# A change to a kernel

A Trainium2 kernel in raw Bass. Each change is traced through the code before it is run; then its result is given, and at the end why.

## The inputs

From the reference program:

~~~python
D_MODEL = 1024
BATCH = 1
SEQ = 256
DEPTH = 1
GRID_W = 64
CTX_LEN = 256
D_MIX = D_MODEL
CONV_CH = D_MIX // 2
CONV_WIDTH = 31
N_HEADS = 8
HEAD_DIM = (D_MIX - CONV_CH) // N_HEADS
ATTN_W = N_HEADS * HEAD_DIM
NA_ROWS = 8
NA_COLS = 16
QB_W = 16
KB_W = 32
N_EXPERTS = 16
D_EXPERT = 2048
EC_FACTOR = 2
N_MOD = 6
EPS = 1e-6
NEG_INF = -1e30
W_IN_COLS = 2 * CONV_CH + 3 * ATTN_W
DEPTH_2 = 2
CHUNK = 64
Q_BLOCK = 128
N_A_LAYERS = DEPTH_2 // 2
N_B_LAYERS = DEPTH_2 - N_A_LAYERS
NEG = -1e30
A_HEADS = 16
A_HEAD_DIM = D_MODEL // A_HEADS
IDX_HEADS = 8
IDX_DIM = 64
TOPK_MAX = 256
A_IN_COLS = A_HEADS * A_HEAD_DIM + 2 * A_HEAD_DIM + IDX_HEADS * IDX_DIM + IDX_DIM + IDX_HEADS
N_BUCKETS = 32
MAX_DISTANCE = 128
B_HEADS = 16
QK_NOPE = 64
QK_ROPE = 32
QK_DIM = QK_NOPE + QK_ROPE
V_DIM = 64
KV_LORA = 256
Q_LORA = 384
ROPE_THETA = 10000.0
D_FF = 4 * D_MODEL
_drawn_inputs = setup_inputs
def setup_inputs(seed=0):
    out = dict(first_inputs(seed))
    for name, value in second_inputs(seed + 1).items():
        if name != "x":
            out[name + "_2"] = value
    return out
def setup_inputs(seed=0):
    import zlib
    import numpy as np
    out = dict(_drawn_inputs(seed))
    spreads = {}
    factors = {'norm_mix_g': 3.491,
     'conv_b': 2.843,
     'conv_ln_g': 3.9,
     'conv_ln_b': 3.824,
     'rpb': 5.154,
     'norm_ffn_g': 2.805,
     'a_q_norm_2': 8.0,
     'a_k_norm_2': 8.0,
     'kv_norm_2': 8.0,
     'kv_lora_norm_2': 8.0,
     'k_norm_2': 8.0,
     'b_attn_norm_2': 8.0,
     'b_q_lora_norm_2': 8.0,
     'b_q_norm_2': 8.0}
    for name, (base, spread) in spreads.items():
        noise = np.random.default_rng([zlib.crc32(name.encode()), seed]).standard_normal(out[name].shape)
        drawn = base * np.exp(spread * noise) if base else spread * noise
        out[name] = jnp.asarray(drawn.astype(out[name].dtype))
    for name, factor in factors.items():
        out[name] = (out[name] * factor).astype(out[name].dtype)
    return out
~~~

## The kernel

This version passes the check below. Parts that the changes do not touch are left out, as marked.

~~~python
from contextlib import ExitStack
import numpy as np
import concourse.bass as bass
from concourse import mybir
F32 = mybir.dt.float32
F32R = mybir.dt.float32r
ALU = mybir.AluOpType
ACT = mybir.ActivationFunctionType
AX = mybir.AxisListType.X
P = 128
T = 256
NT = T // P
D = 1024
KD = D // P
EPS = 1e-6
NEG = -1e30
TAKEN = -3e38
GRID_W = 64
# ... lines 19 to 21 left out
NA_HEADS = 8
NA_ROWS, NA_COLS = 8, 16
HD = 64
# ... lines 25 to 30 left out
HEADS = 16
IDX_HEADS = 8
N_TOP = T // 4
A_COLS = 1736
A_K, A_V, A_QI, A_KI, A_WI = 1024, 1088, 1152, 1664, 1728
N_BUCKETS = 32
REL = 2 * T - 1
QK_NOPE, QK_ROPE, QK_DIM = 64, 32, 96
# ... lines 39 to 41 left out
SLOT = 4096
# ... lines 43 to 46 left out
C_ID, C_TRI, C_ONE, C_IOTA, C_COL, C_CHK, C_COS, C_SIN, C_REV, C_CHR, C_END = (
    0, 128, 256, 384, 416, 480, 608, 672, 736, 864, 992)
V_C, V_CC, V_MIX, V_FFN, V_A, V_KV, V_B, V_MLP = 0, 8, 16, 24, 32, 40, 48, 56
V_CB, V_LG, V_LB, V_KVL, V_QL, V_AQ, V_AK, V_KN, V_QN, V_END = 72, 76, 80, 84, 86, 89, 90, 91, 92, 93
# ... lines 51 to 59 left out
    first = np.clip(qc - NA_COLS // 2, 0, GRID_W - NA_COLS)
# ... lines 61 to 83 left out
        self.fills, self.signals, self.at, self.last, self.marks = [0] * 8, [0] * 8, {}, 7, {}
    def add(self, name, chunk=None, among=range(8)):
# ... lines 86 to 88 left out
        self.last = b
        self.signals[b] += chunk is None
        self.at[name] = (b, self.fills[b], self.signals[b], chunk)
        self.fills[b] += 1
    def mark(self, name):
        self.marks[name] = list(self.fills)
    def bank(self, name):
        return self.at[name][0]
    def filled(self, name):
        b, _, n, chunk = self.at[name]
        return (self.full[b], n) if chunk is None else (self.chunk_used, chunk + 1)
    def fill_sem(self, name):
        return self.full[self.at[name][0]]
    def drain_sem(self, name):
        return self.free[self.at[name][0]]
    def wait_free(self, eng, name):
        b, n, _, _ = self.at[name]
        if n:
            eng.wait_ge(self.free[b], n)
    def wait_all_free(self, eng, mark, among=range(8)):
        for b, n in enumerate(self.marks[mark]):
            if n and b in among:
                eng.wait_ge(self.free[b], n)
class Link:
    def __init__(self, eng, sem):
        self.eng, self.sem, self.n, self.turn = eng, sem, 0, 0
# ... lines 115 to 122 left out
def two_blocks(nc, I, out, rel_scratch):
    ctx = ExitStack()
    with ctx:
        def sb(name, shape, dtype=F32, scope=ctx):
            return scope.enter_context(nc.sbuf_tensor(name, shape, dtype))
        sems = {}
        def sem(name):
            if name not in sems:
                sems[name] = ctx.enter_context(nc.semaphore(name))
            return sems[name]
        REGIONS = {"ring": [SLOTS, SLOT], "xn": [NT, D], "feat": [4096], "big": [6144], "mid": [4096], "low": [4096],
# ... lines 134 to 136 left out
        ring_r, xn_r, feat_r, big_r, mid_r, low_r, prob_r = (sb(n + "_parts", [P] + w, F32R) for n, w in REGIONS.items())
# ... lines 138 to 140 left out
        vT = sb("vT", [P, V_END])
# ... lines 142 to 152 left out
        bank = [ctx.enter_context(nc.psum_tensor(f"bank{b}", [P, 512], F32)) for b in range(8)]
        def cut(region, at, *shape):
            n = int(np.prod(shape))
            v = region[:, at:at + n]
            if len(shape) == 2:
                v = v.rearrange("p (a b) -> p a b", a=shape[0])
            if len(shape) == 3:
                v = v.rearrange("p (a b c) -> p a b c", a=shape[0], b=shape[1])
            return v
# ... lines 162 to 165 left out
        ident, tri, ones, reverse, chkmask_r = (con[:, c:c + P] for c in (C_ID, C_TRI, C_ONE, C_REV, C_CHR))
        iota, colmask, chkmask = con[:, C_IOTA:C_IOTA + CAP], con[:, C_COL:C_COL + GRID_W], con[:, C_CHK:C_CHK + P]
        eps, warm = stat(1), stat(1)
# ... lines 169 to 174 left out
        bias = cut(big, 0, NT, NA_HEADS, T)
# ... lines 176 to 181 left out
        xnf = xn[:, :, :].rearrange("p t d -> p (t d)")
# ... lines 183 to 186 left out
        pexp = [browf[:, 512 * i:512 * i + 512] for i in range(3)]
        pT = [cut(prob, 512 * i, 4, P) for i in range(4)]
# ... lines 189 to 194 left out
        def parts(region, at, *shape):
            n = int(np.prod(shape))
            return tuple(cut(region, at + i * n, *shape) for i in range(2))
# ... lines 198 to 205 stand in the diff
        score, work = browf[:, 1024:1280], browf[:, 1280:1536]
        hkv, hb = parts(feat_r, 0, KD, T), parts(mid_r, 0, KD, T)
        ckr, dq = cut(xnf, 0, NT, KV_LORA + QK_ROPE), cut(xnf, 576, NT, Q_LORA)
        ckvT, dqT = parts(low_r, 0, 2, T), parts(low_r, 1024, 3, T)
        kv = cut(mid, 0, NT, HEADS, 2 * HD)
        K3, Q3 = cut(big, 0, NT, HEADS, QK_DIM), cut(big, 3072, NT, HEADS, QK_DIM)
# ... lines 212 to 217 stand in the diff
            return w[:, a:b].rearrange("(k p) n -> p k n", p=P)
        w_mod, w_in, w_out = I["w_mod"][0], I["w_in"][0], I["w_out"][0]
        chunks = []
        def chunk(src):
# ... lines 222 to 237 left out
        FIRST_SPLIT = len(chunks)
        A_CUTS = [(1024, 1536), (1536, A_COLS), (0, 512), (512, 1024)]
        pa_c = [chunk(cols(I["a_w_in_2"][0], a, b)) for a, b in A_CUTS]
        wo2 = [chunk(cols(I["a_w_o_2"][0], 512 * n, 512 * (n + 1))) for n in range(2)]
        first_mlp = [len(chunks)]
# ... lines 243 to 246 left out
        wo3 = [chunk(cols(I["b_w_o_2"][0], 512 * n, 512 * (n + 1))) for n in range(2)]
# ... lines 248 to 278 left out
        def split_no(n):
            return early_split.index(n) if n < FIRST_EXP else len(early_split) + n - FIRST_SPLIT
# ... lines 281 to 285 left out
        def loaded(n, width):
            return place(n)[:, 0:width]
        def high(n, width):
            return ring_r[:, high_slot(n), 0:width]
        def low_part(n, width):
            return big_r[:, 0:width] if n == proj["k"] else ring_r[:, slot(n), 0:width]
        def split_as(n, k, width):
            return tuple(v(n, k * width).rearrange("p (k n) -> p k n", k=k) for v in (high, low_part))
        def width_of(n):
            return SLOT if chunks[n] is None else chunks[n].shape[1] * chunks[n].shape[2]
        slot_full = [sem(f"slot_full{s}") for s in range(SLOTS + len(extra))]
        chunk_used = sem("chunk_used")
        banks = Banks([sem(f"bank_full{b}") for b in range(8)], [sem(f"bank_free{b}") for b in range(8)], chunk_used)
        def group(*names, chunk=None, among=range(8)):
            for i, name in enumerate(names):
                banks.add(name, chunk if i == len(names) - 1 else None, among)
# ... lines 302 to 315 left out
        N_AT = 16
        MODS_AT = (2, 5, 8, 11)
        def attention_groups(pre, n, among=range(8), beside={}):
# ... lines 319 to 341 left out
        group(*(f"x2T{i}" for i in range(4)), "lg", "ab2", "affT", "mkT", "pos", among=range(4))
        banks.mark("experts")
# ... lines 344 to 354 stand in the diff
        group(*(f"bT{i}" for i in range(4)), among=range(6))
        group("ckr0", "ckr1", chunk=dkv_c)
        group("dq0", "dq1", chunk=dq_c)
        group("ckvT")
        group(*(f"ukv{t}{n}" for t in range(NT) for n in range(4)), chunk=ukv_c)
        group("dqT0", "dqT1")
# ... lines 361 to 367 stand in the diff
        def index_group(g):
            if g < 2:
# ... lines 370 to 400 stand in the diff
        def bk(name):
            return bank[banks.bank(name)]
# ... lines 403 to 410 left out
        top8 = stat(8)
        aff, mk, posm = (stat(NT * N_EXP).rearrange("p (t e) -> p t e", t=NT) for _ in range(3))
        lg_m, lg_s, lg_r = stat(NT), stat(NT), stat(NT)
        hs = [stat(NT * HEADS) for _ in range(3)]
        wis = stat(NT * IDX_HEADS).rearrange("p (t h) -> p t h", t=NT)
        at_m, at_s, at_r = (stat(8).rearrange("p (b h) -> p b h", b=4) for _ in range(3))
# ... lines 417 to 467 left out
        def _(pool):
# ... lines 469 to 473 left out
            def weights_low(n):
                width = width_of(n)
                pool.wait_ge(sem("w_high"), split_no(n) + 1)
                pool.tensor_tensor(low_part(n, width), loaded(n, width), high(n, width).bitcast(F32), ALU.subtract)\
                    .then_inc(sem("w_low_in"), 1)
# ... lines 479 to 488 left out
                pool.wait_ge(sem("w_high" if half else "a_high"), 1)
# ... lines 490 to 499 left out
            pool.dma_start(gfin, gf.to_broadcast([P, D])).then_inc(sem("ld_gfin"), 16)
            pool.wait_ge(sem("xf"), NT)
# ... lines 502 to 516 stand in the diff
            def rows(v, src, r):
# ... lines 518 to 558 left out
            act.wait_ge(sem("eps"), 1)
# ... lines 560 to 563 left out
            def weights_high(n, b=0):
                width = width_of(n)
                full, count = loads(n)
                act.wait_ge(full, b * (16 * 6 // RAW) + count)
                if last_user(n, high_slot(n)):
                    act.wait_ge(chunk_used, b * 6 + last_user(n, high_slot(n)))
                act.activation(high(n, width), loaded(n, width), ACT.Copy).then_inc(sem("w_high"), 1)
# ... lines 571 to 583 left out
                    .then_inc(sem("w_high" if half else "a_high"), 1)
# ... lines 585 to 613 left out
            def attend(pre, step, out, signal, last_exp=None):
                def exp(i):
                    _, n, heads = step(i)
                    act.wait_ge(sem(pre + "_max"), i + 1)
                    for h in range(heads):
                        last = act.activation(pexp[i % 3][:, h * n:(h + 1) * n], bk(f"{pre}S{i}")[:, h * n:(h + 1) * n],
                                              ACT.Exp, bias=at_m[:, i % 4, h:h + 1], accum_out=at_s[:, i % 4, h:h + 1])
                    last.then_inc(banks.drain_sem(f"{pre}S{i}"), 1)
                def output(i):
                    dst, src = out(i)
                    act.wait_ge(*banks.filled(f"{pre}O{i}"))
                    act.activation(dst, src, ACT.Copy).then_inc(signal(i), 1)
                exp(0)
                for i in range(N_AT):
# ... lines 628 to 631 left out
                    _, n, heads = step(i)
                    n = heads * n // P
                    act.wait_ge(*banks.filled(f"{pre}T{i}"))
                    act.activation(pT[i % 4][:, 0:n, :], bk(f"{pre}T{i}")[:, 0:n * P].rearrange("p (a b) -> p a b", a=n),
                                   ACT.Copy).then_inc(banks.drain_sem(f"{pre}T{i}"), 1)
# ... lines 637 to 642 stand in the diff
                    .then_inc(sem("ln_sd"), 1)
            attend("na", local_step, na_out, lambda i: banks.drain_sem(f"naO{i}"), conv_deviation)
            for i in range(2):
                act.wait_ge(*banks.filled(f"yT{i}"))
                for m in (2 * i, 2 * i + 1):
                    last = act.activation(mixT[:, m, :], bk(f"yT{i}")[:, (m % 2) * T:(m % 2 + 1) * T], ACT.Silu,
                                          bias=vT[:, V_LB + m:V_LB + m + 1], scale=vT[:, V_LG + m:V_LG + m + 1])
# ... lines 650 to 709 left out
            def project_out(i):
                a, b = A_CUTS[i]
                act.wait_ge(*banks.filled(f"pa{i}1"))
                act.activation(pa[:, 1, a:b], bk(f"pa{i}1")[:, 0:b - a], ACT.Copy).then_inc(banks.drain_sem(f"pa{i}1"), 1)
            def head_rms(name, n, scale, count):
# ... lines 715 to 738 stand in the diff
            mlp_units(0)
# ... lines 740 to 789 left out
            def heads_out(name, dst, v, pairs):
                for i in pairs:
                    act.wait_ge(*banks.filled(f"{name}{i}"))
                    act.activation(dst[0:QK_DIM, 2 * i:2 * i + 2, :],
                                   bk(f"{name}{i}")[0:QK_DIM, :].rearrange("p (a b) -> p a b", a=2), ACT.Copy,
# ... lines 795 to 802 stand in the diff
            mlp_units(1)
        @block.tensor
        def _(pe):
            def need(n, turn=0):
                full, count = loads(n)
# ... lines 808 to 810 left out
            def end(ins, name):
                ins.then_inc(chunk_used if banks.at[name][3] is not None else banks.fill_sem(name), 1)
# ... lines 813 to 824 left out
            def token_major(name, hT, w, n0, width):
# ... lines 826 to 829 left out
                end(last, name)
# ... lines 831 to 838 stand in the diff
                return pe.matmul(out, a[0], b[0], start=False, stop=stop, skip_group_check=True)
# ... lines 840 to 924 left out
            def attend(pre, step, scores, outputs, between=None):
                def score_group(i):
                    banks.wait_free(pe, f"{pre}S{i}")
                    _, n, heads = step(i)
                    for h in range(heads):
                        q, k = scores(i, h)
                        last = pe.matmul(bk(f"{pre}S{i}")[:, h * n:(h + 1) * n], q, k, start=True, stop=True)
                    end(last, f"{pre}S{i}")
                score_group(0)
                score_group(1)
                for i in range(N_AT + 1):
# ... lines 936 to 944 left out
                    if i:
                        pe.wait_ge(*drained(f"{pre}T{i - 1}"))
                        banks.wait_free(pe, f"{pre}O{i - 1}")
# ... lines 948 to 953 stand in the diff
# ... lines 954 to 1082 left out
            with pe.Fori(1, N_EXP) as e:
# ... lines 1084 to 1096 stand in the diff
            turn_tokens(pa[:, :, A_QI:A_KI], "qiT", 2, reverse)
            banks.wait_free(pe, "wi")
# ... lines 1099 to 1102 left out
            pe.wait_ge(sem("dup"), 1)
# ... lines 1104 to 1110 left out
            for g in range(6):
                t, n, heads = index_group(g)
                banks.wait_free(pe, f"ix{g}")
                for j, h in enumerate(heads):
                    p0 = HD * (h % 2)
# ... lines 1116 to 1127 stand in the diff
                    pe.wait_ge(sem("q_normed"), i // 2 + 1)
                banks.wait_free(pe, f"q2T{i}")
                for k in (2 * i, 2 * i + 1):
                    for t in range(NT):
                        c = (k % 2) * T + t * P
# ... lines 1133 to 1153 stand in the diff
                    n = mlp_chunk(layer, c, False)
# ... lines 1155 to 1221 left out
            for name, src, ready in (("k3T", K3, "k3"), ("q3T", Q3, "q3")):
                for i in range(8):
                    pe.wait_ge(sem(ready), 1 + (name == "q3T" and i >= 4))
                    banks.wait_free(pe, f"{name}{i}")
                    for j in range(2):
                        for t in range(NT):
# ... lines 1228 to 1249 stand in the diff
            mlp(1)
        @block.vector
        def _(dve):
            link = Link(dve, sem("dve_order"))
            def split(ap, a):
                return ap.rearrange("p (a b) -> p a b", a=a)
            def normed(name, dst, src, width, t):
                _, rs, rr = norms[name]
# ... lines 1258 to 1278 left out
            def weights_low(n, turn=0, part=0, of=1):
                width = width_of(n)
                cs = slice(width * part // of, width * (part + 1) // of)
                if part == 0:
                    dve.wait_ge(sem("w_high"), split_no(n) + 1 + turn)
                last = dve.tensor_tensor(low_part(n, width)[:, cs], loaded(n, width)[:, cs], high(n, width)[:, cs].bitcast(F32),
                                         ALU.subtract)
                if part == of - 1:
                    last.then_inc(sem("w_low"), 1)
            dve.memset(eps, EPS).then_inc(sem("eps"), 1)
# ... lines 1289 to 1291 left out
            dve.tensor_copy(vT[:, 0:V_MIX], bk("cvec")[:, 0:V_MIX]).then_inc(banks.drain_sem("cvec"), 1)
# ... lines 1293 to 1298 stand in the diff
            for t in range(NT):
                normed("rx", xn, x, D, t).then_inc(sem("rx_xn"), 1)
# ... lines 1301 to 1402 left out
            def attend(pre, step, add_biases, out=None, between=None):
                def maxima(i):
                    _, n, heads = step(i)
                    s = split(bk(f"{pre}S{i}")[:, 0:heads * n], heads)
                    dve.wait_ge(*banks.filled(f"{pre}S{i}"))
                    add_biases(i, s)
                    dve.tensor_reduce(at_m[:, i % 4, 0:heads], s, AX, ALU.max, negate=True).then_inc(sem(pre + "_max"), 1)
# ... lines 1410 to 1419 left out
                    dve.wait_ge(sem(pre + "_hi"), i + 1)
# ... lines 1421 to 1430 left out
                        between(i)
# ... lines 1432 to 1437 stand in the diff
                if i == TURN1 + 1:
# ... lines 1439 to 1487 left out
            for v in range(2):
                dve.tensor_copy(AB2[:, v, :].rearrange("p (i k) -> p k i", k=2),
                                bk("ab2")[:, 8 * v:8 * v + 8].rearrange("p (k i) -> p k i", k=2))\
# ... lines 1491 to 1499 stand in the diff
            dve.wait_ge(*banks.filled("affT"))
# ... lines 1501 to 1558 left out
            def project_out(i):
                a, b = A_CUTS[i]
                dve.wait_ge(*banks.filled(f"pa{i}0"))
# ... lines 1562 to 1583 stand in the diff
            last.then_inc(sem("dup"), 1)
            plain("qiT", qiT, 2)
            dve.wait_ge(*banks.filled("wi"))
            dve.tensor_scalar(wis, split(bk("wi")[:, 0:NT * IDX_HEADS], NT), IDX_HEADS ** -0.5, None, ALU.mult)\
                .then_inc(banks.drain_sem("wi"), 1)
            dve.wait_ge(*drained("wi"))
# ... lines 1590 to 1633 stand in the diff
                        dve.wait_ge(*banks.filled(f"{name}{t}{n}"))
# ... lines 1635 to 1754 left out
            for part in range(2):
# ... lines 1756 to 1769 left out
                def heads(v, n):
# ... lines 1771 to 1774 left out
                dve.tensor_tensor(qr, qr, rot, ALU.add).then_inc(sem("q3"), 1)
            for i in range(4, 8):
                dve.wait_ge(*banks.filled(f"q3T{i}"))
# ... lines 1778 to 1789 stand in the diff
        "w_out", "norm_ffn_g", "w_router", "w_gate", "w_up", "w_down", "norm_final_g", "rel_bias_2", "a_attn_norm_2",
# ... lines 1791 to 1811 left out
~~~

## The check

Each version is built for the chip and then run in the instruction-level simulator with its race detector on. The run must end, and the outputs must be finite and agree with the reference within bounds. A version can fail by a data race, a semaphore race, a deadlock, NaN or inf, wrong values, a read of memory that it has not written, or a refusal by the build. The simulator fills memory that was never written with NaN and refuses most reads of bytes that still belong to an earlier tile.

## Change 1, to the kernel above

~~~diff
--- before.py
+++ after.py
@@ -198,8 +198,9 @@
         hA2 = parts(feat_r, 0, KD, T)
         hx = [parts(feat_r, 0, KD, T), (cut(low_r, 0, KD, T), cut(mid_r, 2048, KD, T))]
         strips = cut(big, 0, HEADS, 384)
-        bias0 = cut(xnf, 0, HEADS, P)
-        pa, selm = cut(mid, 0, NT, A_COLS), cut(mid, 3472, NT, T)
+        ident_r = xn_r[:, 0, 0:P]
+        squares = cut(prob, 0, 2, NT, 512)
+        pa, selm, selm_r = cut(mid, 0, NT, A_COLS), cut(mid, 3472, NT, T), cut(mid_r, 3472, NT, T)
         qT2, qiT, kT2, kiT = cut(low, 0, KD, T), cut(low, 2048, 4, T), low[:, 3072:3328], low[:, 3328:3584]
         kdup, kidup = cut(low, 3584, NT, P), cut(low, 3840, NT, P)
         rel2 = [browf[:, 512 * i:512 * (i + 1)] for i in range(2)]
@@ -212,6 +213,7 @@
         q_squares, k_squares = cut(browf, 0, NT, HEADS // 2, QK_DIM), cut(prob, 0, NT * HEADS, QK_NOPE)
         kT3, qT3 = cut(low, 0, HEADS, T), cut(feat, 0, HEADS, T)
         boT = parts(big_r, 0, KD, T)
+        bo = cut(xnf, 0, NT, D)
         uT = [parts(prob_r, 0, 4, T), parts(big_r, 4096, 4, T), parts(xn_r[:, :, :].rearrange("p t d -> p (t d)"), 0, 4, T)]
         relu_sb = [browf[:, 512 * i:512 * (i + 1)] for i in range(2)]
         def cols(w, a, b):
@@ -344,11 +346,28 @@
         group(*(f"hT{i}" for i in range(4)), among=range(6))
         for i in range(2):
             group(f"pa{i}0", f"pa{i}1", chunk=pa_c[i])
-        group("qiT0", "qiT1", "wi", "kkT", "ix0", "ix1", "ix2", "ix3", "ix4", "ix5")
-        for i in range(2, 4):
-            group(f"pa{i}0", f"pa{i}1", chunk=pa_c[i])
-        group(*(f"q2T{i}" for i in range(4)))
-        attention_groups("sa", N_AT)
+        banks.mark("score")
+        SCORE = bank[7]
+        unscored = range(7)
+        group("pa20", among=unscored)
+        held_back = banks.bank("pa20")
+        group("qiT0", "qiT1", "wi", "kkT", "ix0", "ix1", "ix2", "ix3", "ix4", "ix5",
+              among=[b for b in unscored if b != held_back])
+        group("pa21", chunk=pa_c[2], among=unscored)
+        group("pa30", "pa31", chunk=pa_c[3], among=unscored)
+        group(*(f"q2T{i}" for i in range(4)), among=unscored)
+        def pair_groups(pre):
+            group(f"{pre}S0", f"{pre}S1")
+            for i in range(N_AT + 2):
+                if i + 2 < N_AT:
+                    group(f"{pre}S{i + 2}")
+                if i < N_AT:
+                    group(f"{pre}T{i}")
+                if 0 < i <= N_AT:
+                    group(f"{pre}O{i - 1}")
+                if i >= 3 and i % 2:
+                    group(f"{pre}X{(i - 3) // 2}")
+        pair_groups("sa")
         out_groups("ao", wo2)
         group(*(f"m0T{i}" for i in range(4)))
         banks.mark("mlp0")
@@ -361,7 +380,7 @@
         for n in range(2):
             group(*(f"uq{t}{2 * n + m}" for t in range(NT) for m in range(2)), chunk=uq_c[n])
         group(*(f"k3T{i}" for i in range(8)), *(f"q3T{i}" for i in range(8)))
-        attention_groups("la", N_AT)
+        pair_groups("la")
         out_groups("bo", wo3)
         group(*(f"m1T{i}" for i in range(4)))
         banks.mark("mlp1")
@@ -370,31 +389,26 @@
                 return 0, P, range(g, IDX_HEADS, 2)
             first = 4 * ((g - 2) // 2) + g % 2
             return 1, T, (first, first + 2)
-        def sparse_heads(i):
+        def pair_heads(i):
             first = 4 * (i % 8 // 2) + i % 2
             return slice(first, first + 3, 2)
+        def head_at(i, h):
+            return pair_heads(i).start + 2 * h
+        def pair_rows(j):
+            return slice(2 * (j % 4), 2 * (j % 4) + 2), slice(P * (j // 4), P * (j // 4 + 1))
         in_parts = [f"{g}{i}" for g, n in (("hT", 4), ("m0T", 4), ("bT", 4), ("bTq", 4)) for i in range(n)]
         in_parts += ["ckvT", "dqT0", "dqT1"] + [f"m1T{i}" for i in range(4)]
+        pool_split = [pa_c[3]] + wo2 + first_mlp[0:1] + wo3 + first_mlp[1:2]
         def hi_out(name):
             return sem("hi_out"), in_parts.index(name) + 1
         def local_step(i):
             return i // 8, 2 * T, 1
         def tile_step(i):
             return i // 8, P * (i // 8 + 1), 2
-        def pair_step(i):
-            return i % 2, P * (i % 2 + 1), 2
         def na_out(i):
             t, h = i // 8, i % 8
             p0 = HD * (h % 2)
             return (mixT[p0:p0 + HD, 4 + h // 2, t * P:(t + 1) * P][:, ::-1], bk(f"naO{i}")[p0:p0 + HD, 0:P])
-        def sa_out(i, part):
-            t, first = i // 8, sparse_heads(i).start
-            p0 = HD * (first % 2)
-            return (hA2[part][p0:p0 + HD, first // 2:first // 2 + 2, t * P:(t + 1) * P][:, :, ::-1],
-                    bk(f"saO{i}")[p0:p0 + HD, 0:T].rearrange("p (a b) -> p a b", a=2))
-        def la_out(i, part):
-            t = i % 2
-            return boT[part][:, i // 2, t * P:(t + 1) * P], bk(f"laO{i}")[:, 0:P]
         def drained(name):
             b, n, _, _ = banks.at[name]
             return banks.free[b], n + 1
@@ -502,15 +516,33 @@
             pool.wait_ge(sem("rel_saved"), 16)
             pool.dma_start(strips, bass.AP(rel_scratch.tensor, 0, [[1, P], [REL, HEADS], [1, 384]]))\
                 .then_inc(sem("ld_strips"), 16)
-            pool.wait_ge(sem("ld_strips"), 16)
-            for t in range(NT):
-                n = P * (t + 1)
-                pool.wait_ge(sem("selected"), t + 1)
-                b = strips[:, :, 0:n] if t else bias0
-                pool.tensor_tensor(b, strips[:, :, P * (1 - t):P * (1 - t) + n],
-                                   selm[:, t, 0:n].unsqueeze(1).to_broadcast([P, HEADS, n]), ALU.add).then_inc(sem("sa_bias"), 1)
-                if t == 0:
-                    pool.wait_ge(sem("sa_bias"), 1)
+            def split_low(n):
+                width = width_of(n) // 4
+                pool.wait_ge(sem("w_high"), split_no(n) + 1)
+                for part in range(4):
+                    cs = slice(width * part, width * (part + 1))
+                    last = pool.tensor_tensor(low_part(n, 4 * width)[:, cs], loaded(n, 4 * width)[:, cs],
+                                              high(n, 4 * width)[:, cs].bitcast(F32), ALU.subtract)
+                last.then_inc(sem("w_low_pool"), 1)
+            def heads_scaled(i):
+                at, n = A_CUTS[i][0], NT * HEADS // 2
+                pool.wait_ge(sem("q_scale"), i - 1)
+                for t in range(NT):
+                    h3 = pa[:, t, at:at + 512].rearrange("p (h d) -> p h d", d=HD)
+                    r = hs[2][:, n * (i - 2) + t * 8:n * (i - 2) + (t + 1) * 8]
+                    last = pool.tensor_tensor(h3, h3, r.unsqueeze(2).to_broadcast([P, 8, HD]), ALU.mult)
+                last.then_inc(sem("q_normed"), 1)
+            pool.wait_ge(sem("dup"), 1)
+            split_low(pa_c[3])
+            heads_scaled(2)
+            heads_scaled(3)
+            split_low(wo2[0])
+            split_low(wo2[1])
+            split_low(first_mlp[0])
+            pool.wait_ge(sem("q3"), 2)
+            split_low(wo3[0])
+            split_low(wo3[1])
+            split_low(first_mlp[1])
         @block.scalar
         def _(act):
             link = Link(act, sem("act_order"))
@@ -637,6 +669,41 @@
                     if i:
                         output(i - 1)
                 output(N_AT - 1)
+            def attend_pairs(pre, token_out, parts_out):
+                def exp(i):
+                    _, n, heads = tile_step(i)
+                    act.wait_ge(sem(pre + "_max"), i + 1)
+                    for h in range(heads):
+                        last = act.activation(pexp[i % 3][:, h * n:(h + 1) * n], bk(f"{pre}S{i}")[:, h * n:(h + 1) * n],
+                                              ACT.Exp, bias=at_m[:, i % 4, h:h + 1], accum_out=at_s[:, i % 4, h:h + 1])
+                    last.then_inc(banks.drain_sem(f"{pre}S{i}"), 1)
+                def output(i):
+                    act.wait_ge(*banks.filled(f"{pre}O{i}"))
+                    act.wait_ge(sem(pre + "_scale"), i + 1)
+                    for h in range(2):
+                        c = HD * head_at(i, h)
+                        last = act.activation(token_out[:, i // 8, c:c + HD], bk(f"{pre}O{i}")[:, HD * h:HD * (h + 1)], ACT.Copy,
+                                              scale=at_r[:, i % 4, h:h + 1])
+                    last.then_inc(banks.drain_sem(f"{pre}O{i}"), 1)
+                def high_out(j):
+                    rows, tokens = pair_rows(j)
+                    act.wait_ge(*banks.filled(f"{pre}X{j}"))
+                    act.activation(parts_out[0][:, rows, tokens],
+                                   bk(f"{pre}X{j}")[:, 0:T].rearrange("p (a b) -> p a b", a=2), ACT.Copy).then_inc(sem(pre + "_hi"), 1)
+                exp(0)
+                for i in range(N_AT):
+                    if i + 1 < N_AT:
+                        exp(i + 1)
+                    n = tile_step(i)[1] * 2 // P
+                    act.wait_ge(*banks.filled(f"{pre}T{i}"))
+                    act.activation(pT[i % 4][:, 0:n, :], bk(f"{pre}T{i}")[:, 0:n * P].rearrange("p (a b) -> p a b", a=n),
+                                   ACT.Copy).then_inc(banks.drain_sem(f"{pre}T{i}"), 1)
+                    if i:
+                        output(i - 1)
+                    if i >= 3 and i % 2:
+                        high_out((i - 3) // 2)
+                output(N_AT - 1)
+                high_out(7)
             def conv_deviation():
                 act.wait_ge(sem("ln_var"), 1)
                 act.activation(ln_sd, ln_mv.rearrange("p (t a) -> p t a", t=2)[:, :, 1], ACT.Sqrt, bias=eps)\
@@ -715,24 +782,42 @@
                 act.wait_ge(sem(name + "_ss"), count)
                 act.activation(hs[1][:, 0:n], hs[0][:, 0:n], ACT.Sqrt, bias=eps, scale=scale)\
                     .then_inc(sem(name + "_root"), 1)
+            def query_squares(i):
+                at = A_CUTS[i][0]
+                for t in range(NT):
+                    act.wait_ge(*banks.filled(f"pa{i}{t}"))
+                    act.activation(pa[:, t, at:at + 512], bk(f"pa{i}{t}")[:, :], ACT.Copy)
+                    act.activation(squares[:, i - 2, t, :], bk(f"pa{i}{t}")[:, :], ACT.Square)\
+                        .then_inc(banks.drain_sem(f"pa{i}{t}"), 1)
+            def query_root(i):
+                act.wait_ge(sem("q_ss"), i - 1)
+                n = NT * HEADS // 2
+                cs = slice(n * (i - 2), n * (i - 1))
+                act.activation(hs[1][:, cs], hs[0][:, cs], ACT.Sqrt, bias=eps, scale=1.0 / HD).then_inc(sem("q_root"), 1)
             project_out(0)
             project_out(1)
             head_rms("qk", NT, 1.0 / HD, 1)
+            act.activation(ident_r, ident, ACT.Copy).then_inc(sem("ident_r"), 1)
             weights_high(pa_c[3])
             for g in range(6):
+                if g == 4:
+                    query_squares(2)
                 act.wait_ge(*banks.filled(f"ix{g}"))
                 if g >= 2:
                     act.wait_ge(sem("ix_used"), g - 1)
                 act.activation(rel2[g % 2], bk(f"ix{g}")[:, :], ACT.Relu, scale=HD ** -0.5)\
                     .then_inc(banks.drain_sem(f"ix{g}"), 1)
-            for i in (2, 3):
-                if i == 2:
-                    weights_high(wo2[0])
-                project_out(i)
-                head_rms("qk", 16, 1.0 / HD, i)
+            query_root(2)
+            query_squares(3)
+            weights_high(wo2[0])
+            query_root(3)
             weights_high(wo2[1])
+            for i in range(4):
+                act.wait_ge(*banks.filled(f"q2T{i}"))
+                act.activation(qT2[:, 2 * i:2 * i + 2, :], bk(f"q2T{i}")[:, :].rearrange("p (a b) -> p a b", a=2), ACT.Copy,
+                               scale=vT[:, V_AQ:V_AQ + 1]).then_inc(banks.drain_sem(f"q2T{i}"), 1)
+            attend_pairs("sa", pa, hA2)
             weights_high(first_mlp[0])
-            attend("sa", tile_step, lambda i: sa_out(i, 0), lambda i: sem("sa_hi"))
             warm_root()
             rms("rm0", x, xn, D, residual_done("ao"))
             parts_high("m0T", hA2, v=V_MLP)
@@ -795,8 +880,8 @@
                                    scale=vT[0:QK_DIM, v:v + 1]).then_inc(banks.drain_sem(f"{name}{i}"), 1)
             heads_out("k3T", kT3, V_KN, range(8))
             heads_out("q3T", qT3, V_QN, range(4))
+            attend_pairs("la", bo, boT)
             weights_high(first_mlp[1])
-            attend("la", pair_step, lambda i: la_out(i, 0), lambda i: sem("la_hi"))
             warm_root()
             rms("rm1", x, xn, D, residual_done("bo"))
             parts_high("m1T", hA2, v=V_MLP + KD)
@@ -831,8 +916,10 @@
             def need_split(n, turn=0):
                 if n < FIRST_EXP:
                     pe.wait_ge(sem("w_low_in"), split_no(n) + 1)
+                elif n in pool_split:
+                    pe.wait_ge(sem("w_low_pool"), pool_split.index(n) + 1)
                 else:
-                    pe.wait_ge(sem("w_low"), n - FIRST_SPLIT + 1 + turn)
+                    pe.wait_ge(sem("w_low"), n - FIRST_SPLIT + 1 + turn - sum(m < n for m in pool_split))
             def split_product(out, a, b, start, stop):
                 pe.matmul(out, a[1], b[0], start=start, stop=False, skip_group_check=True)
                 pe.matmul(out, a[0], b[1], start=False, stop=False, skip_group_check=True)
@@ -948,6 +1035,42 @@
                         end(outputs(i - 1), f"{pre}O{i - 1}")
                     if between:
                         between(i)
+            def attend_pairs(pre, scores, outputs, token_out, order):
+                def score_group(i):
+                    banks.wait_free(pe, f"{pre}S{i}")
+                    scores(i)
+                def turn_out(j):
+                    rows, tokens = pair_rows(j)
+                    t = j // 4
+                    pe.wait_ge(*drained(f"{pre}O{8 * t + rows.stop - 1}"))
+                    banks.wait_free(pe, f"{pre}X{j}")
+                    for a in range(2):
+                        k = rows.start + a
+                        last = pe.transpose(bk(f"{pre}X{j}")[:, a * P:(a + 1) * P], token_out[:, t, k * P:(k + 1) * P], order)
+                    end(last, f"{pre}X{j}")
+                score_group(0)
+                score_group(1)
+                for i in range(N_AT + 2):
+                    if i + 2 < N_AT:
+                        score_group(i + 2)
+                    if i < N_AT:
+                        n = tile_step(i)[1]
+                        pe.wait_ge(*drained(f"{pre}S{i}"))
+                        banks.wait_free(pe, f"{pre}T{i}")
+                        for b in range(2 * n // P):
+                            last = pe.transpose(bk(f"{pre}T{i}")[:, b * P:(b + 1) * P], pexp[i % 3][:, b * P:(b + 1) * P], ident)
+                        end(last, f"{pre}T{i}")
+                    if 0 < i <= N_AT:
+                        pe.wait_ge(*drained(f"{pre}T{i - 1}"))
+                        banks.wait_free(pe, f"{pre}O{i - 1}")
+                        nb = tile_step(i - 1)[0] + 1
+                        for h in range(2):
+                            for b in range(nb):
+                                last = pe.matmul(bk(f"{pre}O{i - 1}")[:, HD * h:HD * (h + 1)], pT[(i - 1) % 4][:, h * nb + b, :],
+                                                 outputs(i - 1, h, b), start=(b == 0), stop=(b == nb - 1))
+                        end(last, f"{pre}O{i - 1}")
+                    if i >= 3 and i % 2:
+                        turn_out((i - 3) // 2)
             def na_scores(i, _):
                 h, p0 = i % 8, HD * (i % 2)
                 return qT1[p0:p0 + HD, h // 2, (i // 8) * P:(i // 8 + 1) * P], kT1[p0:p0 + HD, h // 2, :]
@@ -1084,13 +1207,14 @@
                 expert(e, FIRST_EXP + PER_EXP, (e - 1) * (16 * PER_EXP // SLOTS))
             turn_tokens(xn, "hT", ready="ra_xn")
             pe.wait_ge(*drained("hT3"))
-            def project(i):
+            def project(i, tiles=range(NT)):
                 a, b = A_CUTS[i]
                 need_split(pa_c[i])
-                for t in range(NT):
+                for t in tiles:
                     token_major_split(f"pa{i}{t}", hA2, split_as(pa_c[i], KD, b - a), t * P, b - a)
             project(0)
             project(1)
+            project(2, [0])
             for i in range(2):
                 for t in range(NT):
                     pe.wait_ge(*drained(f"pa{i}{t}"))
@@ -1116,12 +1240,20 @@
                     last = pe.matmul(bk(f"ix{g}")[:, j * n:(j + 1) * n], qiT[p0:p0 + HD, h // 2, t * P:(t + 1) * P],
                                      kiT[p0:p0 + HD, 0:n], start=True, stop=True)
                 end(last, f"ix{g}")
-            def sa_scores(i, h):
-                t, n = i // 8, P * (i // 8 + 1)
-                head = sparse_heads(i).start + 2 * h
-                p0 = HD * (head % 2)
-                return qT2[p0:p0 + HD, head // 2, t * P:(t + 1) * P], kT2[p0:p0 + HD, 0:n]
-            project(2)
+            def sa_scores(i):
+                t, n, _ = tile_step(i)
+                s = bk(f"saS{i}")
+                for h in range(2):
+                    hh = head_at(i, h)
+                    p0 = HD * (hh % 2)
+                    pe.matmul(s[:, h * n:(h + 1) * n], qT2[p0:p0 + HD, hh // 2, t * P:(t + 1) * P], kT2[p0:p0 + HD, 0:n],
+                              start=(h == 0), stop=False, skip_group_check=True)
+                if i % 8 == 0:
+                    pe.wait_ge(sem("selected"), t + 1)
+                end(pe.matmul(s[:, 0:2 * n].rearrange("p (a b) -> p a b", a=2), ident_r,
+                              selm_r[:, t, 0:n].unsqueeze(1).to_broadcast([P, 2, n]),
+                              start=False, stop=True, skip_group_check=True), f"saS{i}")
+            project(2, [1])
             project(3)
             for i in range(4):
                 if i % 2 == 0:
@@ -1133,21 +1265,18 @@
                         last = pe.transpose(bk(f"q2T{i}")[:, c:c + P], pa[:, t, k * P:(k + 1) * P], reverse)
                 end(last, f"q2T{i}")
             pe.wait_ge(*drained("q2T3"))
-            def sa_outputs(i):
-                nb = i // 8 + 1
-                for b in range(nb):
-                    last = pe.matmul(sa_out(i, 0)[1], pa[:, b, A_V:A_V + HD], pT[i % 4][:, b:b + nb + 1:nb, :],
-                                     start=(b == 0), stop=(b == nb - 1))
-                return last
-            attend("sa", tile_step, sa_scores, sa_outputs)
-            for i in range(N_AT):
-                pe.wait_ge(*drained(f"saO{i}"))
-            def out_product(names, cs, hT):
-                for t in range(NT):
+            pe.wait_ge(sem("ident_r"), 1)
+            def sa_values(i, h, b):
+                return pa[:, b, A_V:A_V + HD]
+            attend_pairs("sa", sa_scores, sa_values, pa, reverse)
+            def out_product(names, cs, hT, pre):
+                for t in range(NT):
+                    for j in range(4 * t, 4 * t + 4):
+                        pe.wait_ge(*drained(f"{pre}X{j}"))
                     for n, c in enumerate(cs):
                         need_split(c)
                         token_major_split(f"{names}{t}{n}", hT, split_as(c, KD, 512), t * P, 512)
-            out_product("ao", wo2, hA2)
+            out_product("ao", wo2, hA2, "sa")
             def mlp(layer):
                 n0 = 2 * N_FC * layer
                 def up(c, turn=0, turn_n=0):
@@ -1228,22 +1357,20 @@
                             c = j * T + t * P
                             last = pe.transpose(bk(f"{name}{i}")[0:QK_DIM, c:c + P], src[:, t, 2 * i + j, :], ident)
                     end(last, f"{name}{i}")
-            def la_scores(i, h):
-                t, n, hh = i % 2, P * (i % 2 + 1), 2 * (i // 2) + h
-                return qT3[0:QK_DIM, hh, t * P:(t + 1) * P], kT3[0:QK_DIM, hh, 0:n]
-            def la_outputs(i):
-                nb = i % 2 + 1
-                for b in range(nb):
-                    for h in range(2):
-                        last = pe.matmul(bk(f"laO{i}")[HD * h:HD * h + HD, 0:P], kv[:, b, 2 * (i // 2) + h, HD:],
-                                         pT[i % 4][:, h * nb + b, :], start=(b == 0), stop=(b == nb - 1))
-                return last
+            def la_scores(i):
+                t, n, _ = tile_step(i)
+                for h in range(2):
+                    hh = head_at(i, h)
+                    last = pe.matmul(bk(f"laS{i}")[:, h * n:(h + 1) * n], qT3[0:QK_DIM, hh, t * P:(t + 1) * P],
+                                     kT3[0:QK_DIM, hh, 0:n], start=True, stop=True)
+                end(last, f"laS{i}")
+            def la_values(i, h, b):
+                return kv[:, b, head_at(i, h), HD:]
             pe.wait_ge(*drained("k3T7"))
+            pe.wait_ge(*drained("q3T3"))
             pe.wait_ge(*drained("q3T7"))
-            attend("la", pair_step, la_scores, la_outputs)
-            for i in range(N_AT):
-                pe.wait_ge(*drained(f"laO{i}"))
-            out_product("bo", wo3, boT)
+            attend_pairs("la", la_scores, la_values, bo, ident)
+            out_product("bo", wo3, boT, "la")
             turn_tokens(xn, "m1T", ready="rm1_xn")
             pe.wait_ge(*drained("m1T3"))
             banks.wait_all_free(pe, "mlp1")
@@ -1293,6 +1420,7 @@
             dve.wait_ge(*banks.filled("vT"))
             dve.tensor_copy(vT[:, V_MIX:], bk("vT")[:, V_MIX:V_END]).then_inc(banks.drain_sem("vT"), 1)
             dve.wait_ge(*drained("vT"))
+            dve.tensor_scalar(vT[:, V_AQ:V_AQ + 1], vT[:, V_AQ:V_AQ + 1], HD ** -0.5, None, ALU.mult)
             link(dve.memset(vT[QK_NOPE:QK_DIM, V_KN:V_QN + 1], 1.0))
             dve.tensor_scalar(vT[0:QK_DIM, V_QN:V_QN + 1], vT[0:QK_DIM, V_QN:V_QN + 1], QK_DIM ** -0.5, None, ALU.mult)\
                 .then_inc(sem("qk_gain"), 1)
@@ -1432,6 +1560,31 @@
                 if out:
                     low_outputs(N_AT - 2)
                     low_outputs(N_AT - 1)
+            def attend_pairs(pre, add_biases, parts_out):
+                def maxima(i):
+                    _, n, _ = tile_step(i)
+                    s = split(bk(f"{pre}S{i}")[:, 0:2 * n], 2)
+                    dve.wait_ge(*banks.filled(f"{pre}S{i}"))
+                    add_biases(i, s)
+                    dve.tensor_reduce(at_m[:, i % 4, :], s, AX, ALU.max, negate=True).then_inc(sem(pre + "_max"), 1)
+                def output_scale(i):
+                    dve.wait_ge(*drained(f"{pre}S{i}"))
+                    dve.reciprocal(at_r[:, i % 4, :], at_s[:, i % 4, :]).then_inc(sem(pre + "_scale"), 1)
+                def low_out(j):
+                    rows, tokens = pair_rows(j)
+                    dve.wait_ge(sem(pre + "_hi"), j + 1)
+                    dve.tensor_tensor(parts_out[1][:, rows, tokens], split(bk(f"{pre}X{j}")[:, 0:T], 2),
+                                      parts_out[0][:, rows, tokens].bitcast(F32), ALU.subtract)\
+                        .then_inc(banks.drain_sem(f"{pre}X{j}"), 1)
+                maxima(0)
+                for i in range(N_AT):
+                    if i + 1 < N_AT:
+                        maxima(i + 1)
+                    output_scale(i)
+                    if i >= 4 and i % 2 == 0:
+                        low_out((i - 4) // 2)
+                low_out(6)
+                low_out(7)
             def na_bias(i, s):
                 link(dve.tensor_tensor(s[:, 0, 0:T], s[:, 0, 0:T], bias[:, i // 8, i % 8, :], ALU.add))
             def na_between(i):
@@ -1491,9 +1644,11 @@
                     .then_inc(*((sem("ab2"), 1) if v == 0 else (banks.drain_sem("ab2"), 1)))
             dve.wait_ge(sem("ab2"), 1)
             dve.wait_ge(*drained("ab2"))
-            def take_largest(values, rest, m8, n):
+            def take_largest(values, rest, m8, n, halfway=None):
                 src = values
-                for _ in range(n // 8):
+                for r in range(n // 8):
+                    if r == n // 16 and halfway:
+                        halfway()
                     link(dve.max(m8, src))
                     link(dve.match_replace(rest, m8, src, TAKEN))
                     src = rest
@@ -1562,22 +1717,26 @@
                 dve.tensor_copy(pa[:, 0, a:b], bk(f"pa{i}0")[:, 0:b - a]).then_inc(banks.drain_sem(f"pa{i}0"), 1)
                 for t in range(NT):
                     dve.wait_ge(*drained(f"pa{i}{t}"))
-            def head_norm(at, heads, count):
-                n = NT * heads
-                view = pa[:, :, at:at + heads * HD]
-                squares = prob[:, 0:n * HD]
-                link(dve.tensor_tensor(split(squares, NT), view, view, ALU.mult))
-                dve.tensor_reduce(hs[0][:, 0:n], split(squares, n), AX, ALU.add).then_inc(sem("qk_ss"), 1)
-                dve.wait_ge(sem("qk_root"), count)
-                link(dve.reciprocal(hs[2][:, 0:n], hs[1][:, 0:n]))
-                for t in range(NT):
-                    h3 = split(view[:, t, :], heads)
-                    last = dve.tensor_tensor(h3, h3, hs[2][:, t * heads:(t + 1) * heads].unsqueeze(2)
-                                             .to_broadcast([P, heads, HD]), ALU.mult)
-                return last
+            def key_norm():
+                view = pa[:, :, A_K:A_K + HD]
+                k2 = prob[:, 0:NT * HD]
+                link(dve.tensor_tensor(split(k2, NT), view, view, ALU.mult))
+                dve.tensor_reduce(hs[0][:, 0:NT], split(k2, NT), AX, ALU.add).then_inc(sem("qk_ss"), 1)
+                dve.wait_ge(sem("qk_root"), 1)
+                link(dve.reciprocal(hs[2][:, 0:NT], hs[1][:, 0:NT]))
+                return dve.tensor_tensor(view, view, hs[2][:, 0:NT].unsqueeze(2).to_broadcast([P, NT, HD]), ALU.mult)
+            def query_scale(i):
+                n = NT * HEADS // 2
+                cs = slice(n * (i - 2), n * (i - 1))
+                for t in range(NT):
+                    dve.wait_ge(*drained(f"pa{i}{t}"))
+                dve.tensor_reduce(hs[0][:, cs], squares[:, i - 2, :, :].rearrange("p t (h d) -> p (t h) d", d=HD), AX, ALU.add)\
+                    .then_inc(sem("q_ss"), 1)
+                dve.wait_ge(sem("q_root"), i - 1)
+                dve.reciprocal(hs[2][:, cs], hs[1][:, cs]).then_inc(sem("q_scale"), 1)
             project_out(0)
             project_out(1)
-            link(head_norm(A_K, 1, 1))
+            link(key_norm())
             for half in range(2):
                 dve.tensor_copy(kdup[:, :, HD * half:HD * half + HD], pa[:, :, A_K:A_K + HD])
                 last = dve.tensor_copy(kidup[:, :, HD * half:HD * half + HD], pa[:, :, A_KI:A_KI + HD])
@@ -1590,44 +1749,34 @@
             dve.wait_ge(*banks.filled("kkT"))
             dve.tensor_scalar(kT2, bk("kkT")[:, 0:T], vT[:, V_AK:V_AK + 1], None, ALU.mult)
             dve.tensor_copy(kiT, bk("kkT")[:, T:2 * T]).then_inc(banks.drain_sem("kkT"), 1)
+            banks.wait_all_free(dve, "score", [7])
             for g in range(6):
                 t, n, heads = index_group(g)
                 dve.wait_ge(*drained(f"ix{g}"))
                 for j, h in enumerate(heads):
-                    r, w, s = rel2[g % 2][:, j * n:(j + 1) * n], wis[:, t, h:h + 1], score[:, 0:n]
+                    r, w, s = rel2[g % 2][:, j * n:(j + 1) * n], wis[:, t, h:h + 1], SCORE[:, 0:n]
                     if h == 0:
                         last = dve.tensor_scalar(s, r, w, None, ALU.mult)
                     else:
-                        last = dve.scalar_tensor_tensor(out=s, in0=r, scalar=w, in1=s, op0=ALU.mult, op1=ALU.add)
+                        last = dve.scalar_tensor_tensor(out=score[:, 0:n] if h == IDX_HEADS - 1 else s, in0=r, scalar=w, in1=s,
+                                                        op0=ALU.mult, op1=ALU.add)
                     if j < len(heads) - 1:
                         link(last)
                 last.then_inc(sem("ix_used"), 1)
                 dve.wait_ge(sem("ix_used"), g + 1)
                 if g in (1, 5):
                     link(dve.tensor_tensor(score[:, n - P:n], score[:, n - P:n], chkmask_r, ALU.add))
-                    take_largest(score[:, 0:n], work[:, 0:n], top8, N_TOP)
+                    take_largest(score[:, 0:n], work[:, 0:n], top8, N_TOP, t == 1 and (lambda: query_scale(3)))
                     link(dve.tensor_tensor(selm[:, t, 0:n], work[:, 0:n], score[:, 0:n], ALU.not_equal))
-                    dve.tensor_scalar(selm[:, t, 0:n], selm[:, t, 0:n], -1.0, -NEG, ALU.add, ALU.mult)\
+                    dve.tensor_scalar(selm_r[:, t, 0:n], selm[:, t, 0:n], -1.0, -NEG, ALU.add, ALU.mult)\
                         .then_inc(sem("selected"), 1)
-                if g == 1:
-                    weights_low(pa_c[3])
-            for i in (2, 3):
-                project_out(i)
-                head_norm(A_CUTS[i][0], 8, i).then_inc(sem("q_normed"), 1)
-                dve.wait_ge(sem("q_normed"), i - 1)
-            for i in range(4):
-                dve.wait_ge(*banks.filled(f"q2T{i}"))
-                dve.tensor_scalar(qT2[:, 2 * i:2 * i + 2, :], split(bk(f"q2T{i}")[:, :], 2), vT[:, V_AQ:V_AQ + 1], HD ** -0.5,
-                                  ALU.mult, ALU.mult).then_inc(banks.drain_sem(f"q2T{i}"), 1)
+                if g == 3:
+                    query_scale(2)
+            dve.wait_ge(sem("ld_strips"), 16)
             def sa_bias(i, s):
                 t, n, _ = tile_step(i)
-                dve.wait_ge(sem("sa_bias"), t + 1)
-                b = strips[:, sparse_heads(i), 0:n] if t else bias0[:, sparse_heads(i), :]
-                link(dve.tensor_tensor(s, s, b, ALU.add))
-            def sa_between(i):
-                if i < 12:
-                    weights_low((wo2[0], wo2[1], first_mlp[0])[i // 4], part=i % 4, of=4)
-            attend("sa", tile_step, sa_bias, sa_out, sa_between)
+                link(dve.tensor_tensor(s, s, strips[:, pair_heads(i), P * (1 - t):P * (1 - t) + n], ALU.add))
+            attend_pairs("sa", sa_bias, hA2)
             def residual(name, norm):
                 for t in range(NT):
                     for n in range(2):
@@ -1778,12 +1927,9 @@
                 dve.tensor_scalar(qT3[0:QK_DIM, 2 * i:2 * i + 2, :], split(bk(f"q3T{i}")[0:QK_DIM, :], 2), vT[0:QK_DIM, V_QN:V_QN + 1],
                                   None, ALU.mult).then_inc(banks.drain_sem(f"q3T{i}"), 1)
             def la_mask(i, s):
-                n = s.shape[2]
+                n = tile_step(i)[1]
                 link(dve.tensor_tensor(s[:, :, n - P:n], s[:, :, n - P:n], chkmask.unsqueeze(1).to_broadcast([P, 2, P]), ALU.add))
-            def la_between(i):
-                if i < 12:
-                    weights_low((wo3[0], wo3[1], first_mlp[1])[i // 4], part=i % 4, of=4)
-            attend("la", pair_step, la_mask, la_out, la_between)
+            attend_pairs("la", la_mask, boT)
             residual("bo", "rm1")
             mlp(1, "x_out")
 _INS = ["x", "c", "ctx", "c_ctx", "w_mod", "b_mod", "norm_mix_g", "w_in", "conv_w", "conv_b", "conv_ln_g", "conv_ln_b", "rpb",
~~~

### Trace

1. Hunks in order.
- Views: `bias0` goes. `ident_r` = `xn_r[:, 0, 0:P]`, `squares` in `prob` 0..2048, `selm_r` over `mid_r` 3472..3984, `bo` over all of `xnf`.
- Groups: bank 7 becomes `SCORE`. `pa20` moves before the ix groups; pa2x, pa3x, q2T and ix use banks 0..6. `pair_groups` orders S, T, O, X.
- Helpers: `pair_heads`, `head_at`, `pair_rows`, `pool_split`; `sa_out`, `la_out`, `pair_step` removed.
- Pool: bias adds removed; `split_low` (`w_low_pool`) and `heads_scaled` (`q_normed`) added.
- ACT: `attend_pairs`, `query_squares`, `query_root`, `ident_r`, q2T drains; `weights_high(first_mlp[...])` moves after attention.
- PE: `need_split` counts, `attend_pairs`, early `project(2, [0])`, mask matmul, per-tile X waits.
- DVE: V_AQ pre-scaled, `attend_pairs`, `key_norm`, `query_scale`, SCORE accumulation.

2. `ident_r` sits on xn. The hT transposes read xn. ACT writes `ident_r` after `project_out(1)` has waited for a pa1 fill, which PE issues after `drained("hT3")`. PE waits `sem("ident_r"), 1` before the scores. The next xn writer, rm0, follows the "ao" residual. Ordered.

3. `squares` over `prob`: `k2 = prob[:, 0:128]` is read by the `qk_ss` reduce, and ACT waits `qk_ss` in `head_rms` before `query_squares(2)`. pT[0] is written after `sa_max` 1, which follows both `query_scale` calls on DVE. No overlap in time.

4. Banks. Call pa20's bank p (mod 7). The next ten groups rotate over the other six, taking the printed `last` as a rotation: qiT0 p+1, qiT1 p+2, wi p+3, kkT p+4, ix0 p+5, ix1 p+6, ix2 p+1, ix3 p+2, ix4 p+3, ix5 p+4. Then pa21 p+5, pa30 p+6, pa31 p. ix4 and ix5 need only the wi and kkT drains. pa21 needs ix0 drained, and pa31 needs pa20 drained.

5. Can the ix loops deadlock? At g=4 ACT runs `query_squares(2)` and waits for pa20 and pa21. PE reaches pa21 after ix5, whose banks do not depend on ix4. DVE finishes g=3, increments `ix_used` to 4, then waits for drained pa20/pa21, increments `q_ss`, and waits `q_root` 1. ACT needs `ix_used` 3 for g=4 and 4 for g=5; both are already there. It then reaches `query_root(2)`. Closed.

6. `query_scale(3)` runs at r = 64//16 = 4 of g=5's selection. It waits for pa30/pa31: PE needs `w_low_pool` 1, which Pool gives after `dup` and `w_high` for pa_c[3], issued by ACT before the ix loop. `query_root(3)` follows `weights_high(wo2[0])`, whose chunk users do not wait on DVE here. `t == 1 and (lambda...)` gives False at g=1, harmless. No cycle.

7. pa_c[2] is now needed earlier. None of the printed DVE lines from `project_out` on splits it, so its `weights_low` lies in omitted lines before them; pa20 therefore does not wait on its own drains.

8. SCORE: DVE waits all fills of bank 7 free at mark "score". Can PE's first saS in bank 7 overtake t=1 scoring? `selected` 1 alone would not stop it. But PE first waits `drained("q2T3")`; q2T2 needs `q_normed` 2, from Pool after `q_scale` 2, which DVE gives during g=5's selection, after the final SCORE read. Head 7 occurs at g=1 (1,3,5,7) and g=5 (5,7), both last, so `score` is fully written first. Each scalar_tensor_tensor has one PSUM tensor input, within the Trainium skill's PSUM rule, and fp32 writes are legal.

9. hs slices: i=2 uses 0..16, i=3 uses 16..32, layout t*8+h, as `(t h)` gives. Pool reads pa after ACT's Copy and Square: DVE waited for both drains before `q_scale`. Pool's two writes are disjoint and the last increments; each Q7 core takes its share in order, so no cross-core read arises. q2T waits `q_normed` 1 and 2.

10. Weight counts. pa_c[3] has `w_low_pool` 1, wo2 2 and 3, first_mlp[0] 4, wo3 5 and 6, first_mlp[1] 7, matching Pool's order. For others `w_low` drops one per earlier pool chunk: pa_c[2] stays 3, the chunk after first_mlp[0] drops 4. Pool waits `w_high` in ACT's printed order. `q3` reaches 2 from its two parts. A direct wait on `w_low` in omitted lines cannot be seen.

11. sa scores. Head 0 starts and clears the bank's bits; head 1 with start=False overwrites cleared columns; the mask matmul has N=2n, at most 512, and adds. Zeros times -1e30 stay zero, so no NaN. Both heads have the same parity, hence one row tile; the K=128 mask matmul overlaps those rows. Is `selm_r` ready? PE waits `selected` 1 at i=0 and 2 at i=8. Query rows of qT2 and selm are both reversed, so identity is right. Strips slices equal the old ones, and DVE waits `ld_strips` itself.

12. Pairs. i=0 gives heads 0,2; i=1 gives 1,3; i=15 gives 13,15. X0 at i=3 waits O1; X7 at i=17 waits O15. `pair_rows(7)` is rows 6..8, tile 1. Output columns HD*head then transpose into row k = heads 2k, 2k+1. `reverse` undoes query order in sa; la uses `ident`. pT index h*nb+b agrees with pexp's h*n layout. pa outputs fill columns below 1024, clear of A_V=1088, after q2T read them.

13. Bank cycle in attention: S, T, O each trip and X on odd trips. X{j} is issued at trip 2j+3; for X0 to X3, eight groups later comes S{2j+8} at trip 2j+6. DVE drains X{j} at trip 2j+4, needing S{2j+5}, issued at trip 2j+3. From S4 to S13, S{i}'s bank returns at T{i}, which waits drained S{i} anyway. From T2 to T10, T{i} (even) returns at O{i+1}. No cycle, and `pair_groups` has PE's order.

14. Rings of four and three. at_r: `output_scale(i+4)` waits exp(i+4), issued after ACT's output(i). at_m: maxima(i+4) follows output_scale(i), which waited for exp(i). pexp: exp(i+3) follows filled T{i}. pT: trip i+4 follows filled O{i}. The last trip does output(15), then high_out(7), while DVE ends with low_out(6), low_out(7). All close.

15. Destinations. hA2 was last read by pa31, before attention. boT covers K3/Q3, whose transposes are drained by `k3T7`, `q3T3`, `q3T7`. bo covers ckr and dq, consumed before `la_max`. `out_product` waits drained X of its tile, so both parts have landed.

16. V_AQ scaling follows `drained("vT")` and precedes later DVE increments such as `q_ss`, which ACT awaits before q2T. ACT Copy with a per-partition scale is already the form in `heads_out`. The la mask takes n from tile_step, matching i//8.

17. No fault was reached. The riskiest new access is DVE's unregistered use of bank 7 against PE's saS groups; the halfway `query_scale(3)` feeding `q_normed` and `pe.wait_ge(*drained("q2T3"))` closes it. What remains is omitted code that might wait on `w_low` directly, and builder treatment of the mixed F32 and F32R group. The forecast is a pass.

Verdict before the run: it passes the check (chance of passing: 83 in 100).

### Result

The version passed the check.

## Why change 1 passed

A near version failed with a data race:

~~~text
RaceCondition: Single-core race (core 0)
READ(feat) without proper synchronization with prior op WRITE(feat) which is Activation instruction #405, but this READ is only synchronized with Activation instructions through #404.
Prior Instruction I-1295 : ACT Activation wait:S[bank_full4]>=27 out=[dt.float32@feat_set+512:[[4096, 96], [1, 512]]] in=[dt.float32@bank4_set:[[512, 96], [1, 512]], 0, dt.float32@vT_set+92:[[93, 96], [1, 1]], 0] func=ActivationFunctionType.Copy  update:S[bank_free4]++1
[cut]
~~~

From that version to this one:

~~~diff
--- before.py
+++ after.py
@@ -1248,5 +1248,5 @@
                     p0 = HD * (hh % 2)
                     pe.matmul(s[:, h * n:(h + 1) * n], qT2[p0:p0 + HD, hh // 2, t * P:(t + 1) * P], kT2[p0:p0 + HD, 0:n],
-                              start=True, stop=False, skip_group_check=True)
+                              start=(h == 0), stop=False, skip_group_check=True)
                 if i % 8 == 0:
                     pe.wait_ge(sem("selected"), t + 1)
@@ -1368,4 +1368,5 @@
                 return kv[:, b, head_at(i, h), HD:]
             pe.wait_ge(*drained("k3T7"))
+            pe.wait_ge(*drained("q3T3"))
             pe.wait_ge(*drained("q3T7"))
             attend_pairs("la", la_scores, la_values, bo, ident)
~~~

The easiest place to break is the first latent score group. `q3T0` to `q3T3` are copied into `qT3` by ACT, `q3T4` to `q3T7` by DVE. `drained("k3T7")` and `drained("q3T7")` therefore cover no ACT copy of `q3T`. `banks.wait_free` for `laS0` covers only `q3T0`'s bank. `head_at(0, 1)` is now 2, and that head lies in `q3T1`.

The near run names that copy: `feat_set+512` is head 2 × 256 columns, `vT_set+92` is `V_QN`, and it updates `bank_free4`. The read was synchronized only through #404, likely `q3T0`; the reader is likely `laS0`'s second matmul. `pe.wait_ge(*drained("q3T3"))` waits for ACT's last `q3T` copy; ACT's strict FIFO covers the earlier ones. Before the change, `pair_step` took heads 0 and 1, both in `q3T0`, so bank reuse likely protected them (`attention_groups` is left out).

The other differing line guards values. By the PSUM page, a second `start=True` clears head 0's bits across the bank, so the mask matmul would overwrite head 0's scores. `start=(h == 0)` keeps them. That effect was not run separately. The deciding rule, that a wait must cover the writer of the bytes read, comes from the message and code.

On a chip. No chip run of this version is shown, and a pass in the simulator leaves that open.

The trace in hindsight. The forecast was right. Step 11 closed the accumulation risk exactly. Step 15 quoted `q3T3` only for the K3/Q3 transposes and never asked who writes `qT3` before `laS0` reads head 2, so the race risk was only partly closed. Step 14 is false in "The last trip does output(15), then high_out(7)": trip 15 does `output(14)` and `high_out(6)`; `output(N_AT - 1)` and `high_out(7)` follow the loop. Step 7 and the `last` rotation in step 4 rested on left-out lines. The pass settles, for the checker, the doubts about direct `w_low` waits and the mixed F32 and F32R group.

To carry over. When attention heads are paired anew, list which engine drained each transposed block the first score group reads, and check that a wait covers that engine's last drain rather than relying on bank reuse. Where a later matmul must add onto columns that several matmuls wrote in one bank and quadrant, allow `start` only on the first there; `la_scores` keeps `start=True` on both heads because no later matmul adds to them.
